# A change to a kernel

A Trainium2 kernel in raw Bass. Each change is traced through the code before it is run; then its result is given, and at the end why.

## The inputs

From the reference program:

~~~python
D_MODEL = 1024
BATCH = 1
SEQ = 1024
DEPTH = 1
GRID_W = 64
CTX_LEN = 256
N_MOD = 6
POOL_WINDOWS = (2, 4, 8, 16)
N_POOL_GROUPS = 4
POOL_GROUP_DIM = D_MODEL // 8
POOL_WIDTH = N_POOL_GROUPS * POOL_GROUP_DIM
HEAD_DIM = 64
NA_HEADS = (D_MODEL // 2) // HEAD_DIM
NA_WIDTH = NA_HEADS * HEAD_DIM
NA_ROWS = 8
NA_COLS = 16
D_FF = 4 * D_MODEL
ROPE_THETA = 10000.0
EPS = 1e-6
IN_WIDTH = POOL_WIDTH + 3 * NA_WIDTH + 2 * D_MODEL
SPLIT_POINTS = (POOL_WIDTH, POOL_WIDTH + NA_WIDTH, POOL_WIDTH + 2 * NA_WIDTH,
                POOL_WIDTH + 3 * NA_WIDTH, POOL_WIDTH + 3 * NA_WIDTH + D_MODEL)
KV_START = POOL_WIDTH + NA_WIDTH
KV_END = POOL_WIDTH + 3 * NA_WIDTH
kernel_name = "hybrid_pool_natten_dit_block"
_drawn_inputs = setup_inputs
def setup_inputs(seed: int = 0) -> dict:
    key = jax.random.key(seed)
    ks = jax.random.split(key, 19)
    f32 = jnp.float32
    nrm = lambda k, shape, s: jax.random.normal(k, shape, f32) * s
    return {
        "x": nrm(ks[0], (BATCH, SEQ, D_MODEL), 1.0),
        "c": nrm(ks[1], (BATCH, D_MODEL), 1.0),
        "ctx": nrm(ks[2], (BATCH, CTX_LEN, D_MODEL), 1.0),
        "c_ctx": nrm(ks[3], (D_MODEL,), 1.0),
        "ada_w": nrm(ks[4], (DEPTH, D_MODEL, N_MOD * D_MODEL), D_MODEL ** -0.5),
        "ada_b": nrm(ks[5], (DEPTH, N_MOD * D_MODEL), 0.02),
        "norm1_g": 1.0 + nrm(ks[6], (DEPTH, D_MODEL), 0.05),
        "norm2_g": 1.0 + nrm(ks[7], (DEPTH, D_MODEL), 0.05),
        "w_in": nrm(ks[8], (DEPTH, D_MODEL, IN_WIDTH), D_MODEL ** -0.5),
        "pool_w": nrm(ks[9], (DEPTH, N_POOL_GROUPS, POOL_GROUP_DIM, POOL_GROUP_DIM), POOL_GROUP_DIM ** -0.5),
        "pool_scale": 1.0 + nrm(ks[10], (DEPTH, POOL_WIDTH), 0.1),
        "q_norm_g": 1.0 + nrm(ks[11], (DEPTH, HEAD_DIM), 0.05),
        "k_norm_g": 1.0 + nrm(ks[12], (DEPTH, HEAD_DIM), 0.05),
        "rpb": nrm(ks[13], (DEPTH, NA_HEADS, 2 * NA_ROWS - 1, 2 * NA_COLS - 1), 0.2),
        "w_branch_pool": nrm(ks[14], (DEPTH, POOL_WIDTH, D_MODEL), POOL_WIDTH ** -0.5),
        "w_branch_na": nrm(ks[15], (DEPTH, NA_WIDTH, D_MODEL), NA_WIDTH ** -0.5),
        "w_out": nrm(ks[16], (DEPTH, D_MODEL, D_MODEL), D_MODEL ** -0.5),
        "mlp_w1": nrm(ks[17], (DEPTH, D_MODEL, D_FF), D_MODEL ** -0.5),
        "mlp_w2": nrm(ks[18], (DEPTH, D_FF, D_MODEL), D_FF ** -0.5),
    }
def setup_inputs(seed=0):
    import zlib
    import numpy as np
    out = dict(_drawn_inputs(seed))
    spreads = {}
    factors = {'norm1_g': 2.932, 'q_norm_g': 8.0, 'k_norm_g': 8.0, 'rpb': 8.0}
    for name, (base, spread) in spreads.items():
        noise = np.random.default_rng([zlib.crc32(name.encode()), seed]).standard_normal(out[name].shape)
        drawn = base * np.exp(spread * noise) if base else spread * noise
        out[name] = __import__('jax').numpy.asarray(drawn.astype(out[name].dtype))
    for name, factor in factors.items():
        out[name] = (out[name] * factor).astype(out[name].dtype)
    return out
~~~

## The kernel

This version passes the check below. Parts that the changes do not touch are left out, as marked.

~~~python
from contextlib import ExitStack
import numpy as np
import concourse.bass as bass
from concourse import mybir
P = 128
D = 1024
L = 1024
CTX = 256
T = L + CTX
KD = D // P
NT = L // P
NTA = T // P
# ... lines 13 to 16 left out
NG = 4
PAD = 8
# ... lines 19 to 27 left out
HALF = 512
# ... lines 29 to 32 left out
U_POOL = 0
# ... lines 34 to 51 left out
class Steps:
    def __init__(self, eng, sem):
        self.eng, self.sem, self.base, self.n = eng, sem, 0, 0
# ... lines 55 to 59 left out
    def link(self, ins):
        self.done(ins)
        self.wait()
# ... lines 63 to 72 left out
def build_in(nc, a, out, ctx):
    KB = 1024
    CONST = 32 * KB
    H = 35 * KB
    R = H + 80 * KB
    base = 16 * KB + 512
    def at(name, shape, dt, off):
        return nc.alloc_sbuf_tensor_at(name, shape, dt, offset=base + off)
# ... lines 81 to 84 left out
    def const(name, shape, dt=F32):
        nonlocal off
        n = 4 * int(np.prod(shape[1:]))
        t = at(name, shape, dt, off)
        off += (n + 31) // 32 * 32
        assert off <= H
        return t
    ident = const("ident", [P, P])
    ones = const("ones", [P, P])
    c_col = const("c_col", [P, KD, 2])
    c_sig = const("c_sig", [P, KD, 2])
    c_silu = const("c_silu", [P, KD, 2])
    norm_g = const("norm_g", [P, 2, KD])
    ada_b = const("ada_b", [P, 48])
    pscale = const("pscale", [P, NG])
    edge_inv = const("edge_inv", [P, NG, 2 * PAD])
    edge_tmp = const("edge_tmp", [P, PAD])
    mod1 = const("mod1", [P, 16, 2])
    gain1 = const("gain1", [P, KD, 2])
# ... lines 104 to 109 left out
    cmax = const("cmax", [P, 2])
    smax = const("smax", [P, 2])
    nmax = const("nmax", [P, 2])
    den = const("den", [P, 4])
    rden = const("rden", [P, 4])
# ... lines 115 to 125 stand in the diff
    poolT_lo = at("poolT_lo", [P, NG, L], F32R, R + 48 * KB)
    W = L + 2 * PAD
    up = at("up", [P, W], F32, R + 64 * KB)
    win = [at(f"win{n}", [P, W], F32, R + 64 * KB + 4160 * (n + 1)) for n in range(2)]
    dT_hi = at("dT_hi", [P, L], F32R, R + 64 * KB + 12480)
    dT_lo = at("dT_lo", [P, L], F32R, R + 64 * KB + 16576)
    pw_lo = at("pw_lo", [P, NG, P], F32R, R + 64 * KB + 20672)
    pw_raw = at("pw_raw", [P, NG, P], F32, R + 89088)
    pw_hi = at("pw_hi", [P, NG, P], F32R, R + 91136)
# ... lines 135 to 139 left out
    qrT = at("qrT", [P, L], F32R, R)
    qpT = at("qpT", [P, L], F32R, R + 4 * KB)
    krT_hi = at("krT_hi", [P, L], F32R, R + 8 * KB)
    krT_lo = at("krT_lo", [P, L], F32R, R + 12 * KB)
    kcT_hi = at("kcT_hi", [P, CTX], F32R, R + 16 * KB)
    kcT_lo = at("kcT_lo", [P, CTX], F32R, R + 17 * KB)
    vcur = at("vcur", [P, NTA, P], F32, R + 18 * KB)
# ... lines 147 to 150 left out
    z = at("z", [P, NTA, 384], F32, R + 32 * KB)
    nrm = at("nrm", [P, NTA, 256], F32, R + 47 * KB)
# ... lines 153 to 161 left out
    na_in = at("na_in", [P, PAIRS - 1, NT, P], F32, H + 40 * KB)
    naT_hi = [at(f"naT_hi{k}", [P, L], F32R, R + (48 + 8 * k) * KB) for k in range(PAIRS)]
    naT_lo = [at(f"naT_lo{k}", [P, L], F32R, R + (52 + 8 * k) * KB) for k in range(PAIRS)]
    g1diag = at("g1diag", [P, KD, P], F32, H + 72 * KB)
    m_in = [at(f"m_in{n}", [P, 2, L], F32, H + kb * KB) for n, kb in enumerate((24, 56, 16, 64, 72))]
    mT_hi = at("mT_hi", [P, KD, L], F32R, H)
    mT_lo = at("mT_lo", [P, KD, L], F32R, H + 32 * KB)
    xn = at("xn", [P, NT, D], F32, R + 32 * KB)
    nx = [at("nx0", [P, 4, D], F32, R + 64 * KB), at("nx1", [P, 4, D], F32, H + 64 * KB)]
    gb = at("gb", [P, D], F32, R + 80 * KB)
# ... lines 172 to 174 left out
    h2_hi = at("h2_hi", [P, KD, L], F32R, H)
    h2_lo = at("h2_lo", [P, KD, L], F32R, H + 32 * KB)
    aT_hi = at("aT_hi", [P, FCH, L], F32R, H + 64 * KB)
    aT_lo = at("aT_lo", [P, FCH, L], F32R, R + 64 * KB)
    relu = at("relu", [P, 2, HALF], F32, R + 84 * KB)
    ytmp = at("ytmp", [P, 2, HALF], F32, R + 88 * KB)
    ps = ctx.enter_context(nc.psum_tensor("ps", [P, 8, HALF], F32))
    bank = [ps[:, b, :] for b in range(8)]
    psflat = ps[:, :, :].rearrange("p b n -> p (b n)")
    spill_m = nc.dram_tensor("spill_m", (KD, P, 2, L), F32, kind="Internal").ap()
    spill_na = nc.dram_tensor("spill_na", (PAIRS - 1, P, NT, P), F32, kind="Internal").ap()
    def hi(s):
        return (ringA_hi if s < 3 else ringB_hi)[:, s % 3, :]
    def lo(s):
        return (ringA_lo if s < 3 else ringB_lo)[:, s % 3, :]
    def raw(r):
        return (rawA if r < 2 else rawB)[:, r % 2, :]
    def sem(name):
        return ctx.enter_context(nc.semaphore(name))
# ... lines 194 to 200 stand in the diff
    split = sem("split")
    v_own = sem("v_own")
    a_own = sem("a_own")
# ... lines 204 to 216 stand in the diff
    u_ps = sem("u_ps")
    pads_done = sem("pads_done")
    u_copied = sem("u_copied")
    d_made = sem("d_made")
    d_hi_done = sem("d_hi_done")
# ... lines 222 to 224 left out
    y_done = sem("y_done")
# ... lines 226 to 291 left out
    G_RAW = (0, 1, 2, 3)
    M1_RAW = (0, 1, 2, 0, 1, 2)
    M1_SLOT = (1, 2, 0, 4, 5, 3)
    A_RAW = (0, 1, 0)
    N_RAW = (0, 1, 0, 1)
# ... lines 297 to 302 stand in the diff
    for name, table, turns in (("pool", G_RAW, 1), ("gate", M1_RAW, 4), ("att", A_RAW, PAIRS),
                               ("na", N_RAW, 1), ("out", O_RAW, 1), ("mlp", F_RAW, NFG)):
        raws_before[name] = (table, list(seen))
        for r in table:
            seen[r] += turns
    def landed(phase, turn, r):
        table, before = raws_before[phase]
        s = table[r]
        return s, 16 * (before[s] + turn * table.count(s) + table[:r + 1].count(s))
# ... lines 312 to 326 stand in the diff
        for g in range(NG):
            load("pool", 0, g, U_POOL + g)
        with sp.Fori(0, 4) as j:
            for r in range(6):
                unit = U_GATE + j * 6 + r
                sp.wait_ge(split, unit - 2)
                load("gate", j, r, unit, 1024 if r % 3 < 2 else 512)
        with sp.Fori(0, PAIRS) as p:
            for r, back in ((0, 0), (1, 2), (2, 1)):
                unit = U_ATT + p * 3 + r
                sp.wait_ge(split, unit - back)
                load("att", p, r, unit)
        for r in range(4):
            sp.wait_ge(split, (U_NA, U_NA - 1, U_NA + 1, U_NA + 2)[r])
            load("na", 0, r, U_NA + r)
        for r in range(8):
            if r == 2:
                sp.wait_ge(pv_ps, 8 * HEADS)
            sp.wait_ge(split, U_OUT + (-1, 0, 0, 0, 1, 2, 3, 4)[r])
            load("out", 0, r, U_OUT + r)
        with sp.Fori(0, NFG) as g:
            for r in range(8):
                unit = U_MLP + g * 8 + r
                sp.wait_ge(split, unit - 3)
                load("mlp", g, r, unit)
        for dh in range(2):
            for t in range(NT):
                sp.wait_ge(x_done, 16 * (NFG - 1) + 8 * dh + t + 1)
                sp.dma_start(out[t * P:(t + 1) * P, dh * HALF:(dh + 1) * HALF],
                             xn[:, t, dh * HALF:(dh + 1) * HALF]).then_inc(d_out, 16)
        sp.wait_ge(d_out, 16 * 16)
    @block.gpsimd
    def _(pool):
        def split_unit(phase, turn, r, slot, unit, cols=1024):
            s, count = landed(phase, turn, r)
            pool.wait_ge(d_raw[s], count)
            h, l, w = hi(slot)[:, 0:cols], lo(slot)[:, 0:cols], raw(s)[:, 0:cols]
            nc.gpsimd.tensor_tensor(h, w, ones[:, 0:1].to_broadcast([P, cols]), ALU.mult).then_inc(split_hi, 1)
# ... lines 365 to 371 stand in the diff
            for r in range(6):
                d = j * 2 + r // 3
                if isinstance(j, int) and j == 0:
                    if M1_SLOT[r] < NG:
                        pool.wait_ge(u_ps, 2 * M1_SLOT[r] + 2)
# ... lines 377 to 385 left out
        def gains(p):
            for t in range(NTA):
                pool.wait_ge(zsq_done, p * NTA + t + 1)
                x = slice(0 if t < NT else P, 256)
                nc.gpsimd.tensor_tensor(z[:, t, x], z[:, t, x], qk_g[:, x], ALU.mult).then_inc(zg_done, 1)
        def rotate_k(p):
            TT = nc.gpsimd.tensor_tensor
            pool.wait_ge(nrm_done, 2 * p + 2)
            for hh in range(2):
                x = slice(P + hh * HD, P + (hh + 1) * HD)
                prod = rot_k[:, :, hh, 1, :]
                own.done(TT(prod, nrm[:, 0:NT, x], rope_c[:, :, :], ALU.mult))
# ... lines 398 to 400 left out
                for h in range(2):
                    own.done(TT(th[:, :, :, h, :], xh[:, :, :, 1 - h, :], sh[:, :, :, h, :], ALU.mult))
                own.wait()
                both = [P, NT, 2, HD]
                own.link(TT(rot_k[:, :, hh, :, :], prod.unsqueeze(2).to_broadcast(both),
                            rope_t[:, :, :].unsqueeze(2).to_broadcast(both), ALU.add))
                both = [P, 2, 2, HD]
                TT(kc2[:, :, hh, :, :], nrm[:, NT:NTA, x].unsqueeze(2).to_broadcast(both),
                   ones[:, 0:HD].unsqueeze(1).unsqueeze(1).to_broadcast(both), ALU.mult).then_inc(rotk_done, 1)
# ... lines 410 to 414 left out
        with pool.Fori(0, PAIRS - 1) as p:
            own.enter(p, 0, 8)
            gains(p)
            pool.wait_ge(z_ps, p * NTA + NTA)
# ... lines 419 to 422 left out
        own.leave(PAIRS - 1)
        gains(PAIRS - 1)
        rotate_k(PAIRS - 1)
        pool.wait_ge(z_ps, PAIRS * NTA)
# ... lines 427 to 436 left out
        def mlp_turn(g):
            first = isinstance(g, int)
            for r, (kind, c, slot) in enumerate(MLP_ORDER):
                if kind == "w1" and c >= 2:
                    pool.wait_ge(f1_ps, g * 8 + ((3, 4)[c - 2] if first else 2 * (c - 2) + 2))
                elif kind == "w1":
# ... lines 443 to 446 left out
                elif first:
# ... lines 448 to 454 left out
    @block.tensor
    def _(pe):
        mm = nc.tensor.matmul
        def three(o, wh, wl, xh, xl, first, last):
# ... lines 459 to 514 stand in the diff
                sg, sn, sb = M1_SLOT[3 * e:3 * e + 3]
                for half in range(2):
                    x = slice(half * HALF, (half + 1) * HALF)
                    for n, slot in enumerate((sg, sn)):
                        if half == 0:
# ... lines 520 to 527 stand in the diff
                            w = slice(k * P, (k + 1) * P)
                            last = three(bank[3 * half + n], hi(slot)[:, w], lo(slot)[:, w],
                                         hT_hi[:, k, x], hT_lo[:, k, x], k == 0, k == KD - 1)
                        last.then_inc(m1_ps, 1)
                        if not isinstance(j, int) and e == half == n == 0:
# ... lines 533 to 538 stand in the diff
                        w = slice(k * P, (k + 1) * P)
                        last = three(bank[3 * half + 2], hi(sb)[:, w], lo(sb)[:, w],
                                     poolT_hi[:, k, x], poolT_lo[:, k, x], k == 0, k == NG - 1)
                    last.then_inc(m1_ps, 1)
        def modulation(j):
            pe.wait_ge(acc_ready, j + 1)
            for k in range(KD):
                last = mm(bank[6][:, k:k + 1], acc[:, k * P:(k + 1) * P], ones[:, 0:1],
# ... lines 547 to 551 left out
        def qkv(p, t):
            first = isinstance(p, int)
            if t == 0:
                pe.wait_ge(split, U_ATT + p * 3 + 3)
            if not first:
                pe.wait_ge(z_copied, p * NTA + t)
            elif t >= 2:
                pe.wait_ge(z_copied, t - 1)
            elif t == 1:
# ... lines 561 to 563 left out
            for k in range(KD):
                w = slice(k * P, (k + 1) * P)
                x = slice(t * P, (t + 1) * P)
                last = three(zb[:, c * P:384].rearrange("p (u n) -> p u n", n=P),
                             hT_hi[:, k, x], hT_lo[:, k, x],
# ... lines 569 to 594 left out
        def scores(p, hh, i):
# ... lines 596 to 612 left out
            mm(o, qpT[:, q], kcT_lo[:, :], start=False, stop=True).then_inc(s_ps, 1)
# ... lines 614 to 667 left out
        def turn_result(k, half):
            n = 2 * k + half
            if n == 0:
                pe.wait_ge(z_copied, PAIRS * NTA)
# ... lines 672 to 684 left out
        pe.wait_ge(z_copied, NTA)
# ... lines 686 to 689 left out
        for half in range(2):
# ... lines 691 to 697 left out
        for q in range(4):
            pe.wait_ge(split, U_NA + q + 1)
# ... lines 700 to 712 left out
        def project(dh, t):
# ... lines 714 to 721 left out
            for k in range(KD):
                if n == 0 and k == KD - 1:
                    pe.wait_ge(m_done, 2 * k + 1)
                if t == 0 and k % 2 == 0:
                    pe.wait_ge(split, U_OUT + 4 * dh + k // 2 + 1)
# ... lines 727 to 750 left out
        def hidden(g, n, pos):
# ... lines 752 to 755 left out
            if half == 0:
                pe.wait_ge(split, unit + 1)
# ... lines 758 to 762 left out
            for k in range(KD):
# ... lines 764 to 766 left out
                last = three(bank[n % 4], hi(slot)[:, w], lo(slot)[:, w], h2_hi[:, k, x], h2_lo[:, k, x],
                             k == 0, k == KD - 1)
            last.then_inc(f1_ps, 1)
        def mlp_turn(g):
            first = isinstance(g, int)
            for pos in range(8):
# ... lines 773 to 775 left out
                if first and pos == 3:
                    pe.wait_ge(g_diag, 16)
                    pe.wait_ge(h2_full, 16)
                    for k in range(KD):
                        last = mm(psflat[:, 4 * HALF + k * P:4 * HALF + (k + 1) * P], ones[:, :], g2diag[:, k, :],
                                  start=True, stop=True)
                    last.then_inc(g_ps, 1)
            for dh in range(2):
                for t in range(NT):
# ... lines 785 to 789 left out
                    for f in range(FCH):
                        if n == 0 and first and f == 0:
                            pe.wait_ge(g_ready, 4)
                        if n == 0:
                            pe.wait_ge(a_done, g * 8 + (FIRST_ORDER.index(2 * f) if first else 2 * f) + 1)
                            pe.wait_ge(split, U_MLP + g * 8 + (2, 4, 6, 7)[f] + 1)
                        if n == 4:
                            pe.wait_ge(a_done, g * 8 + (FIRST_ORDER.index(2 * f + 1) if first else 2 * f + 1) + 1)
                        last = three(bank[4 + n % 4], aT_hi[:, f, x], aT_lo[:, f, x],
                                     hi(2 + f)[:, w], lo(2 + f)[:, w], f == 0, f == FCH - 1)
                    last.then_inc(f2_ps, 1)
        mlp_turn(0)
        with pe.Fori(1, NFG) as g:
            mlp_turn(g)
# ... lines 804 to 828 stand in the diff
                q = 2 * g + half
                act.wait_ge(u_ps, q + 1)
                if g:
                    act.wait_ge(d_made, g)
                fn(up[:, PAD + half * HALF:PAD + (half + 1) * HALF], bank[4 + q % 4], ACT.Copy)\
                    .then_inc(u_copied, 1)
        def d_out_hi(g):
            act.wait_ge(d_made, g + 1)
            if g:
                act.wait_ge(y_ps, 2 * g)
            fn(dT_hi[:, :], win[0][:, PAD:PAD + L], ACT.Copy).then_inc(d_hi_done, 1)
        def y_out(g):
            c = POOL_ORDER[g]
# ... lines 842 to 848 stand in the diff
            d_out_hi(g)
            if g:
                y_out(g - 1)
        y_out(NG - 1)
        def gate_turn(j):
            first = isinstance(j, int)
            for e in range(2):
                for half in range(2):
# ... lines 857 to 866 left out
                    fn(sgp[:, half, :], bank[3 * half], ACT.Sigmoid).then_inc(sg_done, 1)
                    act.wait_ge(m1_ps, d * 6 + half * 3 + 2)
                    fn(sgn[:, half, :], bank[3 * half + 1], ACT.Sigmoid).then_inc(sg_done, 1)
# ... lines 870 to 877 left out
        act.wait_ge(y_done, 8)
# ... lines 879 to 882 left out
        act.dma_start(spill_m[KD - 1, :, 1, HALF:L], mpool[:, 1, :]).then_inc(spill_p[1], 16)
        act.wait_ge(m1_ps, 6 * KD)
        act.wait_ge(split, U_ATT)
# ... lines 886 to 888 left out
        def z_out(p, t):
# ... lines 890 to 893 left out
            act.wait_ge(z_ps, p * NTA + t + 1)
# ... lines 895 to 897 left out
            fn(z[:, t, c:384], bank[5 if first and t % 2 else 7][:, c:384], ACT.Copy).then_inc(z_copied, 1)
            act.wait_ge(z_copied, p * NTA + t + 1)
            if t >= 2:
                act.wait_ge(zsum_done, p * NTA + t - 1)
            elif not first:
                act.wait_ge(rotq_done, 2 * p)
            fn(sq[:, t % 2, :], z[:, t, 0:256], ACT.Square).then_inc(zsq_done, 1)
        def qk_root(p):
            act.wait_ge(qk_ms, p + 1)
            fn(rt[:, :], ms[:, :], ACT.Sqrt).then_inc(qk_sqrt, 1)
        def attend(p, ahead):
            if not ahead:
                act.wait_ge(z_ps, PAIRS * NTA)
# ... lines 911 to 915 left out
            for hh in range(2):
# ... lines 917 to 920 left out
                for n in range(7):
# ... lines 922 to 924 left out
                    fn(dst[n][0:m], src[0:m], ACT.Copy).then_inc(t_hi_done, 1)
# ... lines 926 to 961 left out
        def result_hi(k, half):
            act.wait_ge(nat_ps, 2 * k + half + 1)
            b = 7 if k < PAIRS - 1 else 4 + half
            fn(naT_hi[k][:, half * HALF:(half + 1) * HALF], bank[b], ACT.Copy).then_inc(nat_hi_done, 1)
# ... lines 966 to 979 left out
        for half in range(2):
            result_hi(PAIRS - 1, half)
        act.wait_ge(g_ps, 1)
        for n in range(2):
            fn(gb[:, n * HALF:(n + 1) * HALF], bank[6 + n], ACT.Copy).then_inc(g_ready, 1)
        act.dma_start(m_in[4][:, :, :], spill_m[4]).then_inc(d_m[4], 16)
        for d in range(KD):
            for half in range(2):
                x = slice(half * HALF, (half + 1) * HALF)
                act.wait_ge(m_sum, 2 * d + half + 1)
                fn(mT_hi[:, d, x], m_in[M_SLOT[d]][:, 1, x], ACT.Copy).then_inc(m_hi_done, 1)
# ... lines 991 to 996 left out
        def row_squares(t):
# ... lines 998 to 1001 left out
            fn(rt[:, t:t + 1], ms[:, t:t + 1], ACT.Sqrt).then_inc(xsqrt, 1)
# ... lines 1003 to 1023 left out
        def mlp_turn(g):
            first = isinstance(g, int)
            for pos in range(8):
# ... lines 1027 to 1030 left out
                fn(relu[:, pos % 2, :], bank[n % 4], ACT.Relu).then_inc(a_own, 1)
                act.wait_ge(a_own, 16 + g * 8 + pos + 1)
                fn(relu[:, pos % 2, :], relu[:, pos % 2, :], ACT.Square).then_inc(relu_done, 1)
                if first and pos == 3:
                    act.wait_ge(g_ps, 2)
                    for e in range(2):
                        fn(gb[:, e * HALF:(e + 1) * HALF], bank[4 + e], ACT.Copy).then_inc(g_ready, 1)
# ... lines 1038 to 1041 left out
    def _(dve):
        V = nc.vector
        own = Steps(dve, v_own)
        def rsqrt_begin(src, n, count, ready):
            V.tensor_scalar(ms[:, n], src, 1.0 / count, EPS, ALU.mult, ALU.add).then_inc(ready, 1)
        def rsqrt_end(n):
            own.link(V.reciprocal(rs[:, n], rt[:, n]))
            own.link(V.tensor_tensor(rt[:, n], rs[:, n], rs[:, n], ALU.mult))
            own.link(V.tensor_tensor(rt[:, n], rt[:, n], ms[:, n], ALU.mult))
            own.link(V.tensor_scalar(rt[:, n], rt[:, n], -0.5, 1.5, ALU.mult, ALU.add))
# ... lines 1052 to 1092 stand in the diff
            w = WINDOWS[g]
            dve.wait_ge(u_copied, 2 * g + 2)
            dve.wait_ge(pads_done, 2)
            if g:
                dve.wait_ge(d_hi_done, g)
                dve.wait_ge(d_done, g)
            b = (w.bit_length() - 1) % 2
            own.link(V.tensor_tensor(win[b][:, 1:W - 1], up[:, 0:W - 2], up[:, 1:W - 1], ALU.add))
            src, step, lo_i = win[b], 1, 1
            while 2 * step < w:
# ... lines 1103 to 1105 left out
                own.link(V.tensor_tensor(win[b][:, lo_i:hi_i], src[:, lo_i - step:hi_i - step],
                                         src[:, lo_i + step:hi_i + step], ALU.add))
                src, step = win[b], 2 * step
            assert b == 1
            own.link(V.scalar_tensor_tensor(out=win[0][:, PAD:PAD + L], in0=src[:, PAD:PAD + L], scalar=1.0 / w,
                                            in1=up[:, PAD:PAD + L], op0=ALU.mult, op1=ALU.subtract))
            for n, e0 in enumerate((PAD, L)):
                e = slice(e0, e0 + PAD)
                own.link(V.tensor_tensor(edge_tmp[:, :], src[:, e], edge_inv[:, POOL_ORDER[g], n * PAD:(n + 1) * PAD],
                                         ALU.mult))
                ins = V.tensor_tensor(win[0][:, e], edge_tmp[:, :], up[:, e], ALU.subtract)
                if n:
                    ins.then_inc(d_made, 1)
                else:
                    own.link(ins)
            dve.wait_ge(d_hi_done, g + 1)
            V.tensor_tensor(dT_lo[:, :], win[0][:, PAD:PAD + L], dT_hi[:, :].bitcast(F32), ALU.subtract)\
# ... lines 1123 to 1125 left out
        y_lo(NG - 1)
        def gate_turn(j):
            first = isinstance(j, int)
            for e in range(2):
                for half in range(2):
                    d = j * 2 + e
                    for n in range(2):
# ... lines 1133 to 1138 left out
                        else:
                            dve.wait_ge(ada2_used, j * 8 + k)
                            ins = V.scalar_tensor_tensor(out=acc[:, :], in0=ada2[:, n, :], scalar=c_silu[:, k, 0:1],
# ... lines 1142 to 1150 left out
            V.tensor_copy(edge_tmp[:, 0:1], acc[:, 0:1]).then_inc(acc_ready, 1)
# ... lines 1152 to 1158 left out
        own.link(V.scalar_tensor_tensor(out=gain2[:, :], in0=mod2[:, 2, :], scalar=1.0, in1=norm_g[:, 1, :],
                                        op0=ALU.add, op1=ALU.mult))
        dve.wait_ge(m1_ps, 6 * KD)
        dve.wait_ge(sg_done, 4 * KD)
        V.memset(z[:, NT:NTA, 0:P], 1.0).then_inc(z_set, 1)
        V.memset(na_tok[:, 0, 0:1], 0.0).then_inc(na_room, 16)
        dve.wait_ge(d_att, 48)
        V.tensor_scalar(qk_g[:, 0:P], qk_g[:, 0:P], HD ** -0.5, None, ALU.mult).then_inc(gain_set, 1)
        def sum_squares(p, t):
            dve.wait_ge(zsq_done, p * NTA + t + 1)
            V.tensor_reduce(rs[:, 4 * t:4 * t + 4], sq[:, t % 2, :].rearrange("p (s n) -> p s n", n=HD),
                            AX.X, ALU.add).then_inc(zsum_done, 1)
        def qk_mean(p):
            dve.wait_ge(zsum_done, p * NTA + NTA)
# ... lines 1173 to 1176 left out
        def normalise(p, half):
            ts = slice(5 * half, 5 * half + 5)
            dve.wait_ge(zg_done, p * NTA + NTA)
            V.tensor_tensor(nrm[:, ts, :].rearrange("p t (s n) -> p t s n", n=HD),
                            z[:, ts, 0:256].rearrange("p t (s n) -> p t s n", n=HD),
                            rs[:, 20 * half:20 * half + 20].rearrange("p (t s) -> p t s", s=4).unsqueeze(3)
                            .to_broadcast([P, 5, 4, HD]), ALU.mult).then_inc(nrm_done, 1)
        def rotate_q(p, hh):
# ... lines 1185 to 1196 left out
            own.wait()
            V.tensor_tensor(prod, prod, rope_u[:, :, :], ALU.add).then_inc(rotq_done, 1)
        def take_v(p):
            dve.wait_ge(z_copied, p * NTA + NTA)
            V.tensor_copy(vcur[:, :, :], z[:, :, 256:384]).then_inc(v_taken, 1)
        def head_parts(p, hh):
            for n in range(7):
                dve.wait_ge(t_hi_done, p * 14 + hh * 7 + n + 1)
                if 2 <= n < 6:
                    q = (qrT, qpT)[n // 2 - 1][:, (n % 2) * HALF:(n % 2 + 1) * HALF]
                    ins = V.tensor_tensor(q[HD:P], bank[n][0:HD, :], q[0:HD].bitcast(F32), ALU.subtract)
                elif n < 2:
                    x = slice((n % 2) * HALF, (n % 2 + 1) * HALF)
                    ins = V.tensor_tensor(krT_lo[:, x], bank[n], krT_hi[:, x].bitcast(F32), ALU.subtract)
                else:
                    ins = V.tensor_tensor(kcT_lo[:, :], bank[6][:, 0:CTX], kcT_hi[:, :].bitcast(F32), ALU.subtract)
# ... lines 1213 to 1227 left out
        def take_ctx_probs(p, hh, i):
# ... lines 1229 to 1236 left out
            own.wait()
            V.tensor_copy(probT[:, 4:6, :], bank[5][:, 0:CTX].rearrange("p (e n) -> p e n", n=P))\
                .then_inc(ptB_copied, 1)
        def take_values(p, hh, i):
# ... lines 1241 to 1245 left out
            V.tensor_scalar(na_tok[:, i, hh * HD:(hh + 1) * HD], bank[6][:, 0:HD],
                            rden[:, c], None, ALU.mult).then_inc(na_done, 1)
# ... lines 1248 to 1292 left out
        for half in range(2):
# ... lines 1294 to 1301 left out
        dve.wait_ge(z_ps, PAIRS * NTA)
        for k in range(KD):
            V.tensor_scalar(g1diag[:, k, :], ident[:, :], mod2[:, 0, k:k + 1], None, ALU.mult).then_inc(g_diag, 1)
        attend(PAIRS - 1, False)
        for half in range(2):
            result_lo(PAIRS - 1, half)
        for n in range(16):
# ... lines 1309 to 1314 left out
            V.tensor_tensor(m[:, 1, x], m[:, 1, x], m[:, 0, x], ALU.add).then_inc(m_sum, 1)
# ... lines 1316 to 1332 left out
        for dh in range(2):
            for t in range(NT):
# ... lines 1335 to 1340 left out
                V.tensor_tensor(xn[:, t, x], xn[:, t, x], otmp[:, n % 2, :], ALU.add).then_inc(xn_done, 1)
# ... lines 1342 to 1351 left out
        for k in range(KD):
            V.tensor_scalar(g2diag[:, k, :], ident[:, :], mod2[:, 3, k:k + 1], None, ALU.mult).then_inc(g_diag, 1)
        def mlp_turn(g):
# ... lines 1355 to 1364 left out
            for n in range(16):
# ... lines 1366 to 1371 left out
                V.tensor_tensor(xn[:, t, x], xn[:, t, x], ytmp[:, n % 2, :], ALU.add).then_inc(x_done, 1)
# ... lines 1373 to 1392 left out
def bias_layout(rpb):
# ... lines 1394 to 1405 left out
    return out.reshape(HEADS, P, BIASW)
def by_k(w):
    return w.reshape(-1, P, w.shape[1]).transpose(1, 0, 2).reshape(P, -1)
def units_layout(i):
    w_in, w_bp, w_bn = i["w_in"][0], i["w_branch_pool"][0], i["w_branch_na"][0]
    w_out, w1, w2 = i["w_out"][0], i["mlp_w1"][0], i["mlp_w2"][0]
    u = np.zeros((UNITS, P, 1024), np.float32)
    for n, g in enumerate(POOL_ORDER):
        u[U_POOL + n] = by_k(w_in[:, g * P:(g + 1) * P])
    for d in range(KD):
        c = slice(d * P, (d + 1) * P)
        u[U_GATE + 3 * d] = by_k(w_in[:, 2048:3072][:, c])
        u[U_GATE + 3 * d + 1] = by_k(w_in[:, 3072:4096][:, c])
        u[U_GATE + 3 * d + 2, :, 0:512] = by_k(w_bp[:, c])
        u[U_NA + d // 2, :, (d % 2) * 512:(d % 2 + 1) * 512] = by_k(w_bn[:, c])
    for p in range(PAIRS):
        for n in range(3):
            u[U_ATT + 3 * p + n] = by_k(w_in[:, 512 * (n + 1) + p * P:512 * (n + 1) + (p + 1) * P])
    for dh in range(2):
        for n in range(4):
            u[U_OUT + 4 * dh + n] = by_k(w_out[n * 256:(n + 1) * 256, dh * HALF:(dh + 1) * HALF])
    for g in range(NFG):
        for r, (kind, c, _) in enumerate(MLP_ORDER):
            f = slice(g * FG + c * P, g * FG + (c + 1) * P)
            u[U_MLP + 8 * g + r] = by_k(w1[:, f]) if kind == "w1" else w2[f]
    return u
def lay_out(inputs):
    i = {k: np.asarray(v) for k, v in inputs.items()}
    x = i["x"][0]
    ada = i["ada_w"][0]
    col = lambda v: np.ascontiguousarray(v.reshape(-1, P).T)
    g = {
        "x": x,
        "xT": np.concatenate([x, i["ctx"][0]], 0).T.reshape(KD, P, T),
        "c_col": np.stack([col(i["c"][0]), col(i["c_ctx"])], -1),
        "norm_g": np.stack([col(i["norm1_g"][0]), col(i["norm2_g"][0])], 1),
        "ada_b": col(i["ada_b"][0]),
# ... lines 1443 to 1449 stand in the diff
    }
    g.update(shape_constants())
    return {k: np.ascontiguousarray(v) for k, v in g.items()}
def kernel(**inputs):
# ... lines 1454 to 1458 left out
    out = nc.dram_tensor("x_out", (L, D), F32, kind="ExternalOutput").ap()
    build(nc, a, out)
    r = run_bass_kernel_spmd(nc, [arrays], core_ids=[0])
    return r.results[0]["x_out"].reshape(1, L, D)
~~~

## The check

Each version is built for the chip and then run in the instruction-level simulator with its race detector on. The run must end, and the outputs must be finite and agree with the reference within bounds. A version can fail by a data race, a semaphore race, a deadlock, NaN or inf, wrong values, a read of memory that it has not written, or a refusal by the build. The simulator fills memory that was never written with NaN and refuses most reads of bytes that still belong to an earlier tile.

## Change 1, to the kernel above

~~~diff
--- before.py
+++ after.py
@@ -115,11 +115,14 @@
     ringB_hi = at("ringB_hi", [P, 3, 1024], F32R, R)
     ringB_lo = at("ringB_lo", [P, 3, 1024], F32R, R + 12 * KB)
     rawB = at("rawB", [P, 2, 1024], F32, R + 24 * KB)
-    ada1 = at("ada1", [P, 16, 1024], F32, H)
+    ada1 = at("ada1", [P, KD, 2048], F32, H)
     xsq = at("xsq", [P, 2, T], F32, H + 64 * KB)
+    xsum = at("xsum", [P, T], F32, H + 74 * KB)
     xT = at("xT", [P, KD, T], F32, R + 32 * KB)
-    hfull = at("hfull", [P, 2, T], F32, R + 72 * KB)
+    hfull = at("hfull", [P, 2, L], F32, R + 72 * KB)
+    mod_row = at("mod_row", [2, 2048], F32, R + 72 * KB)
     diag = at("diag", [P, NTA, P], F32, R + 82 * KB)
+    rctx = diag[:, 0:CTX // P, :].rearrange("p t n -> p (t n)")
     hT_hi = at("hT_hi", [P, KD, T], F32R, H)
     hT_lo = at("hT_lo", [P, KD, T], F32R, H + 40 * KB)
     poolT_hi = at("poolT_hi", [P, NG, L], F32R, R + 32 * KB)
@@ -194,7 +197,8 @@
     d_const = sem("d_const")
     d_att = sem("d_att")
     d_x = [sem(f"d_x{k}") for k in range(KD)]
-    d_ada1 = [sem(f"d_ada1_{q}") for q in range(4)]
+    d_c = sem("d_c")
+    d_ada1 = [sem(f"d_ada1_{k}") for k in range(KD)]
     d_raw = [sem(f"d_raw{r}") for r in range(4)]
     p_own = sem("p_own")
     split_hi = sem("split_hi")
@@ -204,13 +208,20 @@
     sig_done = sem("sig_done")
     silu_done = sem("silu_done")
     sq_done = sem("sq_done")
+    row_ps = sem("row_ps")
+    row_copied = sem("row_copied")
+    xsum_done = sem("xsum_done")
     ssq_ps = sem("ssq_ps")
     ms_ready = sem("ms_ready")
     sqrt_done = sem("sqrt_done")
     diag_ready = sem("diag_ready")
     rb_ps = sem("rb_ps")
     mod1_ps = sem("mod1_ps")
+    rctx_ready = sem("rctx_ready")
     xr_ready = sem("xr_ready")
+    ctx_xr = sem("ctx_xr")
+    ctx_hi_done = sem("ctx_hi_done")
+    ctx_done = sem("ctx_done")
     h_hi_done = sem("h_hi_done")
     h_done = sem("h_done")
     pw_done = sem("pw_done")
@@ -297,6 +308,7 @@
     O_RAW = (0, 1, 2, 3, 0, 1, 2, 3)
     O_SLOT = (4, 5, 0, 1, 2, 3, 4, 5)
     F_RAW = (0, 1, 2, 3, 0, 1, 2, 3)
+    Y_BANK = (0, 1, 2, 3, 6, 7, 6, 7)
     M_SLOT = (0, 1, 2, 3, 4, 0, 3, 4)
     raws_before = {}
     seen = [0] * 4
@@ -312,15 +324,15 @@
     block = ctx.enter_context(nc.Block())
     @block.sync
     def _(sp):
-        consts = [(ident, "ident"), (ones, "ones"), (c_col, "c_col"), (norm_g, "norm_g"),
+        sp.dma_start(c_col[:], a["c_col"]).then_inc(d_c, 16)
+        for k in range(KD):
+            sp.dma_start(ada1[:, k, :], a["ada1"][k]).then_inc(d_ada1[k], 16)
+        consts = [(ident, "ident"), (ones, "ones"), (norm_g, "norm_g"),
                   (ada_b, "ada_b"), (pscale, "pscale"), (edge_inv, "edge_inv"), (pw_raw, "pool_w")]
         for t, name in consts:
             sp.dma_start(t[:], a[name]).then_inc(d_const, 16)
         for k in range(KD):
             sp.dma_start(xT[:, k, :], a["xT"][k]).then_inc(d_x[k], 16)
-        for q in range(4):
-            sp.dma_start(ada1[:, 4 * q:4 * q + 4, :],
-                         a["ada1"][4 * q:4 * q + 4].rearrange("j p n -> p j n")).then_inc(d_ada1[q], 16)
         def load(phase, turn, r, unit, cols=1024):
             s, _ = landed(phase, turn, r)
             sp.dma_start(raw(s)[:, 0:cols], a["units"][unit, :, 0:cols]).then_inc(d_raw[s], 16)
@@ -365,7 +377,7 @@
             pool.wait_ge(split_hi, unit + 1)
             nc.gpsimd.tensor_tensor(l, w, h.bitcast(F32), ALU.subtract).then_inc(split, 1)
         own = Steps(pool, p_own)
-        pool.wait_ge(d_const, 8 * 16)
+        pool.wait_ge(d_const, 7 * 16)
         for g in range(NG):
             split_unit("pool", 0, g, g, U_POOL + g)
         def gate_turn(j):
@@ -459,56 +471,63 @@
             mm(o, wh, xh, start=first, stop=False)
             mm(o, wh, xl, start=False, stop=False)
             return mm(o, wl, xh, start=False, stop=last)
+        pe.wait_ge(silu_done, 1)
         for k in range(KD):
-            pe.wait_ge(sq_done, k + 1)
-            if k == 0:
-                pe.wait_ge(d_const, 8 * 16)
-            for t in range(NTA):
-                last = mm(bank[0][:, t:t + 1], xsq[:, k % 2, t * P:(t + 1) * P], ones[:, 0:1],
-                          start=(k == 0 and t == 0), stop=(k == KD - 1), skip_group_check=True)
-            last.then_inc(ssq_ps, 1)
-        pe.wait_ge(silu_done, 1)
+            pe.wait_ge(d_ada1[k], 16)
+            for j in range(4):
+                last = mm(bank[4 + j][0:2, :], c_silu[:, k, :], ada1[:, k, j * HALF:(j + 1) * HALF],
+                          start=(k == 0), stop=(k == KD - 1))
+        last.then_inc(row_ps, 1)
+        pe.wait_ge(d_const, 7 * 16)
+        pe.wait_ge(row_copied, 4)
         for j in range(16):
-            pe.wait_ge(d_ada1[j // 4], 16)
-            for k in range(KD):
-                last = mm(bank[4][:, 2 * j:2 * j + 2], ada1[:, j, k * P:(k + 1) * P], c_silu[:, k, :],
-                          start=(k == 0), stop=(k == KD - 1))
+            last = mm(bank[0][:, 2 * j:2 * j + 2], mod_row[:, j * P:(j + 1) * P], ident[0:2, 0:2],
+                      start=True, stop=True)
         last.then_inc(mod1_ps, 1)
+        pe.wait_ge(xsum_done, KD - 1)
+        for t in range(NTA):
+            last = mm(bank[3][:, t:t + 1], xsum[:, t * P:(t + 1) * P], ones[:, 0:1], start=True, stop=True)
+        last.then_inc(ssq_ps, 1)
         for t in range(NTA):
             pe.wait_ge(diag_ready, t + 1)
             last = mm(psflat[:, HALF + t * P:HALF + (t + 1) * P], ones[:, :], diag[:, t, :],
                       start=True, stop=True)
         last.then_inc(rb_ps, 1)
+        def pool_part(q, k):
+            g, x = q // 2, slice((q % 2) * HALF, (q % 2 + 1) * HALF)
+            last = three(bank[4 + q % 4], hi(g)[:, k * P:(k + 1) * P], lo(g)[:, k * P:(k + 1) * P],
+                         hT_hi[:, k, x], hT_lo[:, k, x], k == 0, k == KD - 1)
+            if k == KD - 1:
+                last.then_inc(u_ps, 1)
         def pool_u(g):
             pe.wait_ge(split, U_POOL + g + 1)
             for half in range(2):
-                q = 2 * g + half
-                if q >= 4:
-                    pe.wait_ge(u_copied, q - 3)
+                pe.wait_ge(u_copied, 2 * g + half - 3)
                 for k in range(KD):
-                    if q == 0:
-                        pe.wait_ge(h_done, k + 1)
-                    x = slice(half * HALF, (half + 1) * HALF)
-                    last = three(bank[4 + q % 4], hi(g)[:, k * P:(k + 1) * P], lo(g)[:, k * P:(k + 1) * P],
-                                 hT_hi[:, k, x], hT_lo[:, k, x], k == 0, k == KD - 1)
-                last.then_inc(u_ps, 1)
+                    pool_part(2 * g + half, k)
         def pool_y(g):
             if g == 0:
-                pe.wait_ge(pw_done, 2)
+                pe.wait_ge(pw_done, 1)
             pe.wait_ge(d_done, g + 1)
             for half in range(2):
                 q = 2 * g + half
-                if q >= 4:
-                    pe.wait_ge(y_done, q - 3)
+                if g == 3:
+                    pe.wait_ge(y_done, q - 1)
+                elif g == 2:
+                    pe.wait_ge(u_copied, 8)
                 x = slice(half * HALF, (half + 1) * HALF)
                 c = POOL_ORDER[g]
-                three(bank[q % 4], pw_hi[:, c, :], pw_lo[:, c, :], dT_hi[:, x], dT_lo[:, x],
+                three(bank[Y_BANK[q]], pw_hi[:, c, :], pw_lo[:, c, :], dT_hi[:, x], dT_lo[:, x],
                       True, True).then_inc(y_ps, 1)
-        for g in range(NG):
-            pool_u(g)
-            if g:
-                pool_y(g - 1)
-        pool_y(NG - 1)
+        pe.wait_ge(split, U_POOL + 2)
+        for k in range(KD):
+            pe.wait_ge(h_done, k + 1)
+            for q in range(4):
+                pool_part(q, k)
+        pool_u(2)
+        pool_y(0)
+        pool_u(3)
+        pool_y(1)
         def gate_turn(j):
             for e in range(2):
                 d = j * 2 + e
@@ -520,8 +539,7 @@
                             pe.wait_ge(split, U_GATE + d * 3 + n + 1)
                         if isinstance(j, int) and j == 0 and e == 0:
                             if half == 0 and n == 0:
-                                pe.wait_ge(y_done, 8)
-                                pe.wait_ge(u_copied, 8)
+                                pe.wait_ge(y_done, 2)
                         else:
                             pe.wait_ge(sg_done, d * 4 + half * 2 + n - 3)
                         for k in range(KD):
@@ -533,6 +551,10 @@
                             modulation(j - 1)
                     if half == 0:
                         pe.wait_ge(split, U_GATE + d * 3 + 3)
+                    if isinstance(j, int) and j == 0 and e == half == 0:
+                        pool_y(2)
+                        pool_y(3)
+                        pe.wait_ge(y_done, 8)
                     if not (isinstance(j, int) and j == 0 and e == 0):
                         pe.wait_ge(mp_done, d * 2 + half - 1)
                     for k in range(NG):
@@ -804,25 +826,34 @@
     @block.scalar
     def _(act):
         fn = nc.scalar.activation
-        act.wait_ge(d_const, 8 * 16)
+        act.wait_ge(d_c, 16)
         fn(c_sig[:], c_col[:], ACT.Sigmoid).then_inc(sig_done, 1)
+        act.wait_ge(row_ps, 1)
+        for j in range(4):
+            fn(mod_row[:, j * HALF:(j + 1) * HALF], bank[4 + j][0:2, :], ACT.Copy).then_inc(row_copied, 1)
         for k in range(KD):
             act.wait_ge(d_x[k], 16)
-            if k >= 2:
-                act.wait_ge(ssq_ps, k - 1)
-            fn(xsq[:, k % 2, :], xT[:, k, :], ACT.Square).then_inc(sq_done, 1)
+            if k >= 3:
+                act.wait_ge(xsum_done, k - 2)
+            fn(xsq[:, k % 2, :] if k else xsum[:, :], xT[:, k, :], ACT.Square).then_inc(sq_done, 1)
         act.wait_ge(ms_ready, 1)
         fn(rt[:, 0:NTA], ms[:, 0:NTA], ACT.Sqrt).then_inc(sqrt_done, 1)
+        act.wait_ge(rb_ps, 1)
+        fn(rctx, bank[3][:, 0:CTX], ACT.Copy).then_inc(rctx_ready, 1)
         for k in range(KD):
             act.wait_ge(xr_ready, k + 1)
             if k >= 2:
                 act.wait_ge(h_done, k - 1)
-            fn(hfull[:, k % 2, 0:L], xT[:, k, 0:L], ACT.Identity,
+            fn(hfull[:, k % 2, :], xT[:, k, 0:L], ACT.Identity,
                bias=mod1[:, k, 0:1], scale=gain1[:, k, 0:1]).then_inc(a_own, 1)
-            fn(hfull[:, k % 2, L:T], xT[:, k, L:T], ACT.Identity,
+            act.wait_ge(a_own, k + 1)
+            fn(hT_hi[:, k, 0:L], hfull[:, k % 2, :], ACT.Copy).then_inc(h_hi_done, 1)
+        act.wait_ge(ctx_xr, 1)
+        for k in range(KD):
+            fn(xT[:, k, L:T], xT[:, k, L:T], ACT.Identity,
                bias=mod1[:, k, 1:2], scale=gain1[:, k, 1:2]).then_inc(a_own, 1)
-            act.wait_ge(a_own, 2 * k + 2)
-            fn(hT_hi[:, k, :], hfull[:, k % 2, :], ACT.Copy).then_inc(h_hi_done, 1)
+        act.wait_ge(a_own, 2 * KD)
+        fn(hT_hi[:, :, L:T], xT[:, :, L:T], ACT.Copy).then_inc(ctx_hi_done, 1)
         act.wait_ge(pads_done, 2)
         def u_out(g):
             for half in range(2):
@@ -842,7 +873,7 @@
             for half in range(2):
                 q = 2 * g + half
                 act.wait_ge(y_ps, q + 1)
-                fn(poolT_hi[:, c, half * HALF:(half + 1) * HALF], bank[q % 4], ACT.Copy,
+                fn(poolT_hi[:, c, half * HALF:(half + 1) * HALF], bank[Y_BANK[q]], ACT.Copy,
                    scale=pscale[:, c:c + 1]).then_inc(y_hi_done, 1)
         for g in range(NG):
             u_out(g)
@@ -1052,41 +1083,54 @@
             own.link(V.tensor_tensor(rs[:, n], rs[:, n], rt[:, n], ALU.mult))
         dve.wait_ge(sig_done, 1)
         V.tensor_tensor(c_silu[:], c_col[:], c_sig[:], ALU.mult).then_inc(silu_done, 1)
+        dve.wait_ge(d_const, 7 * 16)
         own.link(V.tensor_copy(pw_hi[:], pw_raw[:]))
-        V.tensor_copy(edge_tmp[:, 0:1], ones[:, 0:1]).then_inc(pw_done, 1)
-        dve.wait_ge(ssq_ps, KD)
-        rsqrt_begin(bank[0][:, 0:NTA], slice(0, NTA), D, ms_ready)
+        V.tensor_tensor(pw_lo[:], pw_raw[:], pw_hi[:].bitcast(F32), ALU.subtract).then_inc(pw_done, 1)
+        for k in range(1, KD):
+            dve.wait_ge(sq_done, k + 1)
+            if k > 1:
+                dve.wait_ge(xsum_done, k - 1)
+            V.tensor_tensor(xsum[:, :], xsum[:, :], xsq[:, k % 2, :], ALU.add).then_inc(xsum_done, 1)
+        dve.wait_ge(mod1_ps, 1)
+        own.link(V.tensor_tensor(mod1[:], bank[0][:, 0:32].rearrange("p (j c) -> p j c", c=2),
+                                 ada_b[:, 0:16].unsqueeze(2).to_broadcast([P, 16, 2]), ALU.add))
+        own.link(V.scalar_tensor_tensor(out=gain1[:], in0=mod1[:, 8:16, :], scalar=1.0,
+                                        in1=norm_g[:, 0, :].unsqueeze(2).to_broadcast([P, KD, 2]),
+                                        op0=ALU.add, op1=ALU.mult))
+        dve.wait_ge(ssq_ps, 1)
+        rsqrt_begin(bank[3][:, 0:NTA], slice(0, NTA), D, ms_ready)
         dve.wait_ge(sqrt_done, 1)
         dve.wait_ge(ms_ready, 1)
         rsqrt_end(slice(0, NTA))
         for t in range(NTA):
             V.tensor_scalar(diag[:, t, :], ident[:, :], rs[:, t:t + 1], None, ALU.mult).then_inc(diag_ready, 1)
-        dve.wait_ge(mod1_ps, 1)
-        own.link(V.tensor_tensor(mod1[:], bank[4][:, 0:32].rearrange("p (j c) -> p j c", c=2),
-                                 ada_b[:, 0:16].unsqueeze(2).to_broadcast([P, 16, 2]), ALU.add))
-        own.link(V.scalar_tensor_tensor(out=gain1[:], in0=mod1[:, 8:16, :], scalar=1.0,
-                                        in1=norm_g[:, 0, :].unsqueeze(2).to_broadcast([P, KD, 2]),
-                                        op0=ALU.add, op1=ALU.mult))
         dve.wait_ge(rb_ps, 1)
         def h_lo(k):
             dve.wait_ge(h_hi_done, k + 1)
-            V.tensor_tensor(hT_lo[:, k, :], hfull[:, k % 2, :], hT_hi[:, k, :].bitcast(F32), ALU.subtract)\
+            V.tensor_tensor(hT_lo[:, k, 0:L], hfull[:, k % 2, :], hT_hi[:, k, 0:L].bitcast(F32), ALU.subtract)\
                 .then_inc(h_done, 1)
         for k in range(KD):
-            V.tensor_tensor(xT[:, k, :], xT[:, k, :], psflat[:, HALF:HALF + T], ALU.mult).then_inc(xr_ready, 1)
+            V.tensor_tensor(xT[:, k, 0:L], xT[:, k, 0:L], psflat[:, HALF:HALF + L], ALU.mult)\
+                .then_inc(xr_ready, 1)
             if k:
                 h_lo(k - 1)
+        dve.wait_ge(rctx_ready, 1)
+        V.tensor_tensor(xT[:, :, L:T], xT[:, :, L:T], rctx.unsqueeze(1).to_broadcast([P, KD, CTX]), ALU.mult)\
+            .then_inc(ctx_xr, 1)
         h_lo(KD - 1)
+        dve.wait_ge(ctx_hi_done, 1)
+        V.tensor_tensor(hT_lo[:, :, L:T], xT[:, :, L:T], hT_hi[:, :, L:T].bitcast(F32), ALU.subtract)\
+            .then_inc(ctx_done, 1)
+        dve.wait_ge(ctx_done, 1)
         V.memset(up[:, 0:PAD], 0.0).then_inc(pads_done, 1)
         V.memset(up[:, PAD + L:W], 0.0).then_inc(pads_done, 1)
-        V.tensor_tensor(pw_lo[:], pw_raw[:], pw_hi[:].bitcast(F32), ALU.subtract).then_inc(pw_done, 1)
         def y_lo(g):
             c = POOL_ORDER[g]
             for half in range(2):
                 q = 2 * g + half
                 dve.wait_ge(y_hi_done, q + 1)
                 x = slice(half * HALF, (half + 1) * HALF)
-                V.scalar_tensor_tensor(out=poolT_lo[:, c, x], in0=bank[q % 4], scalar=pscale[:, c:c + 1],
+                V.scalar_tensor_tensor(out=poolT_lo[:, c, x], in0=bank[Y_BANK[q]], scalar=pscale[:, c:c + 1],
                                        in1=poolT_hi[:, c, x].bitcast(F32), op0=ALU.mult, op1=ALU.subtract)\
                     .then_inc(y_done, 1)
         for g in range(NG):
@@ -1443,7 +1487,7 @@
         "pscale": col(i["pool_scale"][0]),
         "pool_w": i["pool_w"][0].transpose(1, 0, 2),
         "qk_g": np.broadcast_to(np.concatenate([i["q_norm_g"][0]] * 2 + [i["k_norm_g"][0]] * 2), (P, 256)),
-        "ada1": np.stack([by_k(ada[:, j * P:(j + 1) * P]) for j in range(16)]),
+        "ada1": ada[:, 0:2048].reshape(KD, P, 2048),
         "ada2": ada[:, 2048:].reshape(KD, P, 4, 1024).transpose(2, 0, 1, 3).reshape(32, P, 1024),
         "bias": bias_layout(i["rpb"][0]),
         "units": units_layout(i),
~~~

### Trace

1. The diff in order.
   - Layout: `ada1` becomes [P, 8, 2048]. `xsum`, `mod_row` and the view `rctx` (over `diag`) are new, and `hfull` shrinks to [P, 2, L].
   - Semaphores: `d_c`, eight `d_ada1`, `row_ps`, `row_copied`, `xsum_done`, `rctx_ready`, `ctx_xr`, `ctx_hi_done`, `ctx_done`. Table `Y_BANK` is new.
   - Sync: `c_col` and `ada1` load first, and seven constants count on `d_const`.
   - GpSimd: waits 7*16.
   - PE: modulation row in banks 4-7, transposed into bank 0; `ssq` in bank 3; `pool_part` with k outermost; `pool_y` moved partly into the gate turn.
   - ACT: row copies, squares into `xsq`/`xsum`, `rctx`, split image and context passes.
   - DVE: `pw_lo` moves to the start, `xsum` sums, `mod1` before `ssq`, context ops.
   - Host: `ada1` is `ada[:, 0:2048].reshape(KD, P, 2048)`.

2. Places, as offsets. `ada1` is 8*2048*4 = 64 KB, H to H+64. `xsq` is 10 KB, H+64 to H+74. `xsum` is 5 KB, H+74 to H+79, below R = H+80. `hfull` is 8 KB, R+72 to R+80, and `mod_row` has the same bytes in two partitions. `diag` is 10*128*4 = 5120 bytes, R+83968 to R+89088. `pw_raw` starts at R+89088 and `pw_hi` at R+91136. `pw_lo` is at R+65536+20672 = R+86208, with 4*128*4 = 2048 bytes, to R+88256. That range lies inside `diag`; step 8 returns to it.

3. Constants. The list now holds ident, ones, norm_g, ada_b, pscale, edge_inv, pw_raw: seven, matching `7 * 16`. `c_col` is under `d_c`, awaited by ACT; DVE follows through `sig_done`. Every later wait is for the full count. This closes.

4. Modulation row. For k = 0, 3, 7 PE waits `d_ada1[k]` and accumulates `c_silu[:, k, :]` (128x2) against 512 columns into bank 4+j, partitions 0-1. Four groups sit in four banks, so no `start` clears another. The last matmul raises `row_ps`; ACT copies four pieces, `row_copied` reaches 4, and PE transposes with `ident[0:2, 0:2]` into bank 0 columns 2j, 2j+1. Each is a single matmul with nothing to accumulate, so the cleared bits harm nothing. Does `hfull` overwrite `mod_row` early? ACT writes `hfull` after `xr_ready`, which DVE issues after `mod1_ps`. Ordered.

5. Sum of squares. ACT puts k=0 in `xsum`, k=1 in slot 1, k=2 in slot 0. At k=3 slot 1 needs addition 1 finished: `xsum_done >= 1`. At k=7 it waits 5, and slot 1 was last read by addition 5. DVE waits k-1 before each addition, and PE waits 7. `ssq` uses bank 3 columns 0-9; the `rb` writes to bank 3 are reached through `ms_ready`, `sqrt_done` and `diag_ready`, so the DVE read precedes them. This closes.

6. Context scale. `rctx` covers `diag` tiles 0 and 1, written by ACT after `rb_ps`, thus after PE has read all of `diag`. DVE waits `rctx_ready`. `hT_hi` covers old `ada1` bytes, read before `row_ps`; `hT_lo` covers `xsq` and `xsum`, read before `ssq_ps` and `rb_ps`. ACT's last context copy waits `a_own` 16, and the pad memsets over `xT` wait `ctx_done`. Nothing is left open here.

7. Pool order. `pool_part` opens groups q = 0..3 in banks 4-7, one each. `pool_u(2)` waits `u_copied` 1, 2; `pool_u(3)` waits 3, 4. ACT's second `u_out` needs `d_made` 1, which DVE gives from the first group alone. `pool_y(0)` uses banks 0, 1, `pool_y(1)` banks 2, 3. The gate begins after `y_done` 2 in banks 0 and 1; `pool_y(2)` waits `u_copied` 8 for banks 6, 7; `pool_y(3)` waits `y_done` 5, 6; bank 2 follows `y_done` 8. ACT's `d_out_hi(3)` needs `y_ps` 6, which `pool_y(2)` supplies without needing that step. No cycle appears among these lines.

8. Back to `pw_lo`. It used to be written after `h_lo(KD - 1)`. The new line `V.tensor_tensor(pw_lo[:], pw_raw[:], pw_hi[:].bitcast(F32), ALU.subtract).then_inc(pw_done, 1)` stands before the loop `V.tensor_scalar(diag[:, t, :], ident[:, :], rs[:, t:t + 1], ...)`. Does that loop overwrite it? Offset 86208-83968 = 2240 bytes into `diag` is float 560: tile 4, column 48. The end, 4288 bytes, is float 1072: tile 8, column 48. So t = 4..8 cover all 2048 bytes of `pw_lo`; t = 0..3 and t = 9 do not. Is `pw_lo` written again afterwards? The old later write is removed by the diff, and `pw_done` is now awaited as 1, for the early write. The later `rctx` write is 1024 bytes and ends before float 560.

9. What `pool_y` reads. It waits `pw_done` 1 and `d_done`, and `d_done` follows the `diag` writes through `h_done`. Its `three` multiplies `pw_lo[:, c, :]` by `dT_hi`. For c = 0, columns 0-79 hold tile 4 columns 48-127 and columns 80-127 hold tile 5 columns 0-47. Row p therefore has one nonzero, `rs` of its token, at column p-48 (or p+80). For c = 3 the tiles are 7 and 8. `rs` is about 1 for x of unit spread, while true low parts are only the rounding remainder of weights of about 0.088. Each output column gains a whole row of `dT_hi` of unit weight, against a true column of 128 weights with norm about 1. The error is as large as the pool result and finite.

10. Would a race be reported for that overwrite instead? Both writes are on VectorE, whose queue the Trainium skill gives as strict FIFO, though it warns that a same-engine dependency can still need a semaphore. Between them DVE waits on `xsum_done` from later DVE instructions, on `own.link` and on the `ssq_ps` chain, and PE's read comes after both. The overwrite is thus a steady order. The bytes have been written, so neither NaN nor an unwritten read follows.

11. Forecast. The handshakes, banks and counts traced hold. The moved `pw_lo` write is destroyed by `diag` on every schedule, and all four pool groups then use shifted diagonals of `rs` as low weights. This feeds `poolT`, the gated sum and the output, so finite values outside the bounds are expected. A report about the aliased bytes is the lesser possibility.

Verdict before the run: it gives wrong values (chance of passing: 4 in 100).

### Result

The version read memory that it had not written, or went out of bounds.

~~~text
RuntimeError: Attempt to read data for sbuf tensor pw_lo_94 (id: 51) accessed memory that's potentially conflicting with
  - diag_84 (line 80, 
~~~

## Trying a fix

Step 8 found it: the moved write fills `pw_lo`, then `diag` tiles 4 to 8 overwrite its 2048 bytes. The message names reader `pw_lo_94` against `diag_84`, allocated at line 80; its text is cut there. The write must follow `rb_ps`; its old place does, leaving the layout alone.

~~~diff
--- before.py
+++ after.py
@@ -1086,5 +1086,4 @@
         dve.wait_ge(d_const, 7 * 16)
         own.link(V.tensor_copy(pw_hi[:], pw_raw[:]))
-        V.tensor_tensor(pw_lo[:], pw_raw[:], pw_hi[:].bitcast(F32), ALU.subtract).then_inc(pw_done, 1)
         for k in range(1, KD):
             dve.wait_ge(sq_done, k + 1)
@@ -1125,4 +1124,5 @@
         V.memset(up[:, 0:PAD], 0.0).then_inc(pads_done, 1)
         V.memset(up[:, PAD + L:W], 0.0).then_inc(pads_done, 1)
+        V.tensor_tensor(pw_lo[:], pw_raw[:], pw_hi[:].bitcast(F32), ALU.subtract).then_inc(pw_done, 1)
         def y_lo(g):
             c = POOL_ORDER[g]
~~~

PE has read all of `diag` by `rb_ps`, which VectorE awaits before the restored write. `rctx` ends before `pw_lo`, and `dT_lo` ends at its first byte, 86208. `pw_done` still reaches 1, awaited before `pool_y(0)`, so no cycle or count change follows. The remaining risk is a second fault in the new bank order or context passes; the trace's checks of them look sound. Chance of passing: 85 in 100.

The patched version passed the check.

The run confirms the repair in the simulator: the read is accepted, the outputs are within bounds, and no second fault shows in the bank order or context passes; the patched version was not run on a chip. The patch cures the fault. It gives up only the early placement of the `pw_lo` write, which now follows the pad memsets; the rest of the change stays. The two hunks were tested only together.

## Why change 1 failed

The rule that decides the case is in the stated check: most reads of bytes that still belong to another tensor's data are refused, this one among them, so the run stops before any value is compared. Before the change the `pw_lo` write followed the `diag` loop on VectorE and PE's reads of `diag`, so `pw_lo` was the last writer of its bytes.

A chip would be harmed too: by the code's offsets, `pw_lo` would hold parts of diagonals of `rs`, giving finite wrong pool results. That is not run.

The trace in hindsight. Steps 8 and 9 found the cause, and their byte ranges recount correctly. What went wrong was the forecast of its form. Step 10 says "The bytes have been written, so neither NaN nor an unwritten read follows." It took written bytes to be readable under any name, while the stated check also refuses "most reads of bytes that still belong to an earlier tile". Asking whose name last wrote floats 560 to 1071 of `diag` gives `diag`, while the reader names `pw_lo`; that selects the refusal before values matter. Step 11 then ranked the report about aliased bytes as "the lesser possibility", though it is met at the read itself.

Step 9's "as large as the pool result" is an estimate which no run shows. Steps 3 to 7 held as far as the patched version's pass can show: it keeps their counts, banks and handshakes.

To carry over. When a write is moved earlier in a kernel whose named tensors share SBUF offsets, check in bytes which tensor writes that range between the new place and the read; under this checker, most reads under a name other than the last writer's are refused before wrong values can appear.
